# A change to a kernel

A Trainium2 kernel in raw Bass. Each change is traced through the code before it is run; then its result is given, and at the end why.

## The inputs

From the reference program:

~~~python
D_MODEL = 1024
BATCH = 1
SEQ = 256
DEPTH = 1
N_MEM = 256
EPS = 1e-6
GLA_HEADS = 4
GLA_DK = D_MODEL // (2 * GLA_HEADS)
GLA_DV = D_MODEL // GLA_HEADS
GLA_RANK = 16
GLA_GATE_NORM = 16.0
GLA_CHUNK = 64
DSA_HEADS = 8
DSA_KV_HEADS = 2
DSA_HD = D_MODEL // DSA_HEADS
IDX_HEADS = 8
IDX_DIM = 64
TOPK_MAX = 256
Q_BLOCK = 128
REL_BUCKETS = 32
REL_MAX_DIST = 128
X_HEADS = 4
X_HD = D_MODEL // X_HEADS
N_BRANCH = 3
SPLIT_SIZES = (
    GLA_HEADS * GLA_DK,
    GLA_HEADS * GLA_DK,
    GLA_HEADS * GLA_DV,
    GLA_RANK,
    GLA_HEADS * GLA_DV,
    DSA_HEADS * DSA_HD,
    DSA_KV_HEADS * DSA_HD,
    DSA_KV_HEADS * DSA_HD,
    IDX_HEADS * IDX_DIM,
    IDX_DIM,
    IDX_HEADS,
    DSA_HEADS * DSA_HD,
    X_HEADS * X_HD,
    X_HEADS * X_HD,
    N_BRANCH * D_MODEL,
)
W_IN_COLS = 11352
NORM_EPS = 1e-6
GDN_HEADS = 4
GDN_HEAD_DIM = 128
GDN_WIDTH = GDN_HEADS * GDN_HEAD_DIM
GDN_CONV = 4
GDN_CHUNK = 64
NSA_HEADS = 8
NSA_KV_GROUPS = 2
NSA_HEAD_DIM = 64
def setup_inputs(seed=0):
    out = dict(first_inputs(seed))
    for name, value in second_inputs(seed + 1).items():
        if name != "x":
            out[name + "_2"] = value
    return out
def setup_inputs(seed=0):
    import zlib
    import numpy as np
    out = dict(_drawn_inputs(seed))
    spreads = {}
    factors = {'g_mem': 8.0,
     'mix_norm_gain_2': 6.759,
     'gdn_out_norm_gain_2': 8.0,
     'cmp_pos_k_2': 64.0,
     'cmp_pos_v_2': 64.0,
     'ffn_norm_gain_2': 16.561,
     'b_gla_a': 4.151,
     'g_gla': 3.576}
    for name, (base, spread) in spreads.items():
        noise = np.random.default_rng([zlib.crc32(name.encode()), seed]).standard_normal(out[name].shape)
        drawn = base * np.exp(spread * noise) if base else spread * noise
        out[name] = jnp.asarray(drawn.astype(out[name].dtype))
    for name, factor in factors.items():
        out[name] = (out[name] * factor).astype(out[name].dtype)
    return out
~~~

## The kernel

This version passes the check below. Parts that the changes do not touch are left out, as marked.

~~~python
import math
from contextlib import ExitStack
import numpy as np
import concourse.bass as bass
from concourse import mybir
D = 1024
S = 256
KT = D // 128
TT = S // 128
H1, DK, DV, RANK = 4, 128, 256, 16
CH = 64
NCH = S // CH
# ... lines 13 to 21 left out
FT = FFN // 128
# ... lines 23 to 34 left out
    at = 0
# ... lines 36 to 45 left out
    def put(name, value, rows=128):
        at, width = CONST[name]
# ... lines 48 to 102 left out
def build(nc, A, consts, out):
# ... lines 104 to 108 left out
    mm = nc.tensor.matmul
# ... lines 110 to 114 left out
    with ctx:
# ... lines 116 to 141 left out
        prob_at, probT_at, tnh_at = region(3 * 512), region(3 * 512), region(2 * 512)
# ... lines 143 to 182 left out
        def flat(off, n, rows=128):
            assert off + n <= ARENA
            return arena[0:rows, off:off + n]
# ... lines 186 to 194 left out
        ident = const("ident")
# ... lines 196 to 209 left out
        sumsq, rstd, neg_max, p_sum, p_inv, var = (stat[:, 16 * i:16 * i + 16] for i in range(6))
        decay1 = stat[:, 96:112]
        prob, probT = tiled(prob_at, 3, 512), tiled(probT_at, 3, 512)
        nprobT = [flat(probT_at + 384 * i, 384) for i in range(4)]
# ... lines 214 to 218 left out
        state = (flat(xq_at, 1024), flat(xq_at + 1024, 1024), flat(mk_at + 1024, 1024))
        k_d = tiled(mk_at, 4, S)
        kt_tok, expo_last = tiled(mv_at, 8, 128), flat(mv_at + 1024, 1024)
        gq, gk = tiled(gq_at, 4, S), tiled(gk_at, 4, S)
        toep = tiled(gq_at, DH, 256)
        gv = tiled(gv_at, TT, D)
# ... lines 225 to 237 left out
        attT = tiled(relu_at, 8, 128)
# ... lines 239 to 241 left out
        raw, cv, ns = tiled(raw_at, 12, S + 3), tiled(cv_at, 12, S), tiled(ns_at, 8, S)
        v_tok, z2 = tiled(v_tok_at, TT, S), tiled(z2_at, 4, S)
# ... lines 244 to 247 left out
        pcT = flat(xres_at, 8 * S, 16)
# ... lines 249 to 261 left out
        kcT, vcn = flat(kcT_at, 16), flat(vcn_at, 128, 16)
# ... lines 263 to 269 left out
        def piece(w, c0, n, at=0, k0=0, k1=None):
# ... lines 271 to 326 left out
        for c in range(2):
            for q, k0 in enumerate(range(0, FT, 4)):
# ... lines 329 to 343 left out
        def full(name):
            n = turns[name]
            return bank_full[n % 8], n // 8 + 1
        def read(name):
            n = turns[name]
            return bank_read[n % 8], n // 8 + 1
        def bank_of(name):
            return banks[turns[name] % 8]
        merge_slots = [(kind, b, c) for c in range(2) for b in (0, 2) for kind in ("sg", "bo")]
        merge_slots += [(kind, 1, c) for c in range(2) for kind in ("sg", "bo")]
        def index_heads(t, j):
# ... lines 355 to 360 stand in the diff
            loads = [0] * NSLOT
            def open_bank(name):
                n = len(turns)
                turns[name] = n
                if n >= 8:
                    pe.wait_ge(bank_read[n % 8], n // 8)
                return banks[n % 8]
            def done(name, ins):
                ins.then_inc(full(name)[0], 1)
                splits_by[name] = len(splits)
# ... lines 371 to 536 left out
            for j in range(2):
                bank = open_bank(f"ax{j}")
                for hh in range(2):
                    h = 2 * j + hh
                    ins = mm(bank[:, 256 * hh:256 * hh + 256], w_up[:, 128 * h:128 * h + 128], gaT,
# ... lines 542 to 555 left out
            for j in range(TT):
                bank = open_bank(f"at{j}")
                for h in range(H1):
                    ins = mm(bank[:, 128 * h:128 * h + 128], k_d[:, h, 128 * j:128 * j + 128],
                             gq[:, h, 128 * j:128 * j + 128], start=True, stop=True)
                done(f"at{j}", ins)
            pe.wait_ge(signal("gla_kt"), 1)
            for j in range(TT):
                bank = open_bank(f"kt{j}")
                for h in range(H1):
                    ins = nc.tensor.transpose(bank[:, 128 * h:128 * h + 128], gk[:, h, 128 * j:128 * j + 128], ident)
# ... lines 567 to 598 stand in the diff
            for h in range(H1):
                pe.wait_ge(*read(f"og{h}"))
                bank = open_bank(f"yt{h}")
                for c in range(2):
                    for t in range(TT):
                        at = 256 * h + 128 * c
                        ins = nc.tensor.transpose(bank[:, 256 * c + 128 * t:256 * c + 128 * t + 128],
                                                  g_out[:, t, at:at + 128], ident)
                done(f"yt{h}", ins)
            def causal_logits(name, qT, kT_, r):
# ... lines 609 to 618 stand in the diff
                for hh in range(2):
                    h = 2 * j + hh
                    g = h // 4
                    pe.wait_ge(*read(f"dp{h}"))
                    o = bank[:, 256 * hh:256 * hh + 256]
                    mm(o, dv[:, 0, 128 * g:128 * g + 128], probT[:, h % 3, 0:256], start=True, stop=True)
                    ins = mm(o[:, 128:256], dv[:, 1, 128 * g:128 * g + 128], probT[:, h % 3, 256:384],
                             start=False, stop=True, skip_group_check=True)
# ... lines 627 to 630 left out
            def transpose_wide(tag, src, columns):
                for j in columns:
                    pe.wait_ge(signal(f"rows_{tag}"), j // 2 + 1)
                    bank = open_bank(f"T{tag}{j}")
                    for kk in range(2):
                        for t in range(TT):
                            k = 2 * j + kk
                            ins = nc.tensor.transpose(bank[:, 256 * kk + 128 * t:256 * kk + 128 * t + 128],
                                                      src[:, t, 128 * k:128 * k + 128], ident)
# ... lines 640 to 646 stand in the diff
                if s < DH:
                    causal_logits(f"dl{s}", dq[:, s, :], dk[:, s // 4, :], (0, 128))
                if kind == "bo":
# ... lines 650 to 670 left out
            for q in range(2):
                for i in range(KT):
                    s = slice(4 * q, 4 * q + 4)
# ... lines 674 to 744 left out
            for kv in range(2):
                pe.wait_ge(*read(f"sh{kv}"))
# ... lines 747 to 749 left out
            unit_used["w1k"] = unit_used["w1v"] = full("hid")
            pe.wait_ge(*read("rb3"))
            for t in range(TT):
                bank = open_bank(f"kk{t}")
                for h in range(4):
                    ins = nc.tensor.transpose(bank[:, 128 * h:128 * h + 128], cv[:, 4 + h, 128 * t:128 * t + 128], ident)
                done(f"kk{t}", ins)
            for t in range(TT):
                bank = open_bank(f"vt{t}")
                for h in range(4):
                    ins = nc.tensor.transpose(bank[:, 128 * h:128 * h + 128], cv[:, 8 + h, 128 * t:128 * t + 128], ident)
                done(f"vt{t}", ins)
            for name, a in (("kg", 4), ("qg", 0)):
                for t in range(TT):
                    bank = open_bank(f"{name}{t}")
                    for h in range(4):
                        ins = mm(bank[:, 128 * h:128 * h + 128], cv[:, 4 + h, 128 * t:128 * t + 128],
# ... lines 767 to 771 left out
            for g in range(2):
                mm(bank[64 * g:64 * g + 64, 0:15], w2k, hid[:, 15 * g:15 * g + 15], start=True, stop=True)
            for g in range(2):
                ins = mm(bank[0:15, 64 + 64 * g:128 + 64 * g], hid[:, 32 + 15 * g:47 + 15 * g], w2v, start=True, stop=True)
# ... lines 776 to 788 stand in the diff
                for h in range(4):
                    ins = nc.tensor.transpose(bank[:, 128 * h:128 * h + 128], nAm[0][:, 4 * t + h, :], ident)
                done(f"t0{t}", ins)
            def level(n):
                pe.wait_ge(signal("level_mask"), n + 1)
                for t in range(TT):
                    pe.wait_ge(*read(f"{'t0' if n == 1 else 'xt' + str(n - 1)}{t}"))
                    bank = open_bank(f"lz{n}{t}")
                    for h in range(4):
                        ins = mm(bank[:, 128 * h:128 * h + 128], nAm[n % 2][:, 4 * t + h, :], TmT[:, 4 * t + h, :],
                                 start=True, stop=True)
                    done(f"lz{n}{t}", ins)
            def level_end(n):
                for t in range(TT):
                    pe.wait_ge(*read(f"lz{n}{t}"))
                    if n < 5:
                        bank = open_bank(f"xx{n}{t}")
                        for h in range(4):
                            ins = mm(bank[:, 128 * h:128 * h + 128], zst[:, 4 * t + h, :], Tm[:, 4 * t + h, :],
                                     start=True, stop=True)
                        done(f"xx{n}{t}", ins)
                    bank = open_bank(f"xt{n}{t}")
                    for h in range(4):
# ... lines 812 to 837 stand in the diff
            wide_tokens("ma0", h_parts)
            level_end(1)
            pe.wait_ge(signal("cprob"), 1)
            for j in range(4):
                bank = open_bank(f"cp{j}")
                for hh in range(2):
                    for t in range(TT):
                        ins = nc.tensor.transpose(bank[0:15, 256 * hh + 128 * t:256 * hh + 128 * t + 128],
                                                  pc[:, t, 16 * (2 * j + hh):16 * (2 * j + hh) + 15], ident)
# ... lines 847 to 857 left out
            nsa_logits(0)
            nsa_logits(1)
            level_end(5)
            for t in range(TT):
                pe.wait_ge(*read(f"xt5{t}"))
                bank = open_bank(f"u{t}")
                for h in range(4):
                    ins = mm(bank[:, 128 * h:128 * h + 128], TmT[:, 4 * t + h, :], vb[:, 4 * t + h, :], start=True, stop=True)
                done(f"u{t}", ins)
                bank = open_bank(f"wt{t}")
                for h in range(4):
                    ins = mm(bank[:, 128 * h:128 * h + 128], kbe[:, 4 * t + h, :], TmT[:, 4 * t + h, :], start=True, stop=True)
                done(f"wt{t}", ins)
            def gdn_chunk(c):
                t, r = c // 2, 64 * (c % 2)
                if c > 0:
# ... lines 874 to 876 left out
                    for h in range(4):
                        ins = mm(bank[r:r + 64, 128 * h:128 * h + 128], wT[:, 4 * t + h, r:r + 64],
                                 gstate[c - 1][:, 128 * h:128 * h + 128], start=True, stop=True)
                    done(f"ws{c}", ins)
            def gdn_state(c):
                t, r = c // 2, 64 * (c % 2)
                pe.wait_ge(*((signal("v_new"), 1) if c == 0 else read(f"ws{c}")))
                bank = open_bank(f"gs{c}")
                for h in range(4):
                    ins = mm(bank[:, 128 * h:128 * h + 128], kdt[r:r + 64, 4 * t + h, :], v_new[r:r + 64, 4 * t + h, :],
# ... lines 887 to 894 stand in the diff
            nsa_step(0)
            gdn_state(0)
            nsa_step(1)
# ... lines 898 to 910 left out
            for t in range(TT):
                bank = open_bank(f"gd{t}")
                for h in range(4):
                    o = bank[:, 128 * h:128 * h + 128]
                    mm(o, qkT[:, 4 * t + h, :], v_new[:, 4 * t + h, :], start=True, stop=True)
                    for c in (2 * t, 2 * t + 1):
                        if c > 0:
                            r = 64 * (c % 2)
                            ins = mm(o[r:r + 64, :], egc[:, h, 64 * c:64 * c + 64],
                                     gstate[c - 1][:, 128 * h:128 * h + 128], start=False, stop=True,
                                     skip_group_check=True)
# ... lines 922 to 962 left out
            for c in range(2):
                for t in range(TT):
                    open_bank(f"wd{c}{t}")
                for q, k0 in enumerate(range(0, FT, 4)):
                    k1 = min(k0 + 4, FT)
                    if c == 0:
                        if q == 1:
                            ffn_transposes(FT // 2 - 1)
                        pe.wait_ge(*read(f"fT{k1 // 2 - 1}"))
# ... lines 972 to 980 left out
        def _(sp):
            for t in range(TT):
                sp.dma_start(xres[:, t, :], A["x"][0, 128 * t:128 * t + 128, :]).then_inc(signal(f"x_in{t}"), 16)
            sp.dma_start(ident, consts[:, 0:128]).then_inc(signal("ident_in"), 16)
            for i, name in enumerate(order):
# ... lines 986 to 1019 left out
                if name == "zd3":
                    sp.wait_ge(*full("og3"))
                    sp.wait_ge(*full("kt1"))
# ... lines 1023 to 1026 left out
                if name == "sg11b":
                    sp.wait_ge(*full("do3"))
# ... lines 1029 to 1037 left out
                if name == "w2o0a":
                    sp.wait_ge(*full("no3"))
# ... lines 1040 to 1063 left out
        def _(sc):
# ... lines 1065 to 1071 left out
            def squares(tag, src, col, t, wait):
                sc.wait_ge(*wait)
                act(probT[:, 0:2, :].rearrange("p a b -> p (a b)"), src[:, t, :], ACT.Square,
                    accum_out=sumsq[:, col + t:col + t + 1]).then_inc(signal(f"sumsq_{tag}"), 1)
# ... lines 1076 to 1088 left out
            def bank_ready(name):
                highs(splits_by[name] + 2)
                sc.wait_ge(*full(name))
            def bank_reader(name):
                return bank_read[turns[name] % 8]
            def copy(name, dst, src=None, scale=None, inc=None):
                bank_ready(name)
                src = bank_of(name)[:, :] if src is None else src
                act(dst, src, ACT.Copy, scale=1.0 if scale is None else scale).then_inc(inc or bank_reader(name), 1)
            def high_of_transposed(tag, hi):
                for j in range(4):
                    sc.wait_ge(*full(f"T{tag}{j}"))
                    for kk in range(2):
                        k = 2 * j + kk
                        ins = act(hi[:, k, :], bank_of(f"T{tag}{j}")[:, 256 * kk:256 * kk + 256], ACT.Copy,
                                  scale=gain[tag][:, k:k + 1])
# ... lines 1105 to 1112 left out
            def tanh(user, src, bank=None, wait=None, inc=None, n=512):
# ... lines 1114 to 1121 left out
                act(tnh[:, i % 2, 0:n], src, ACT.Tanh, scale=0.5).then_inc(inc or signal("tanh_done"), 1)
# ... lines 1123 to 1155 left out
            def cross_exp(h):
                highs(splits_by[f"xl{h}"] + 2)
                sc.wait_ge(signal("xmax"), h + 1)
                if h == 3:
                    sc.wait_ge(*full("xp0"))
                for t in range(TT):
                    ins = act(prob[:, h % 3, 256 * t:256 * t + 256], bank_of(f"xl{h}")[:, 256 * t:256 * t + 256],
                              ACT.Exp, bias=neg_max[:, 2 * h + t:2 * h + t + 1], scale=256 ** -0.5,
                              accum_out=p_sum[:, 2 * h + t:2 * h + t + 1])
                ins.then_inc(bank_reader(f"xl{h}"), 1)
            def cross_copy(h):
                if h == 3:
                    sc.wait_ge(*full("xo0"))
# ... lines 1169 to 1180 left out
            sc.wait_ge(*full("xl3"))
# ... lines 1182 to 1189 left out
            act(expo, expo, ACT.Ln, bias=1.0).then_inc(signal("gate_ln"), 1)
# ... lines 1191 to 1194 left out
            act(cumlog, expo, ACT.Exp, scale=1 / 16).then_inc(signal("gate_exp"), 1)
            act(k_d, expo, ACT.Exp, scale=-1 / 16).then_inc(signal("gate_exp"), 1)
# ... lines 1197 to 1201 left out
            act(expo_last, expo_last, ACT.Exp, scale=1 / 16).then_inc(signal("gate_exp"), 1)
# ... lines 1203 to 1206 left out
            for j in range(TT):
                copy(f"kt{j}", kt_tok[:, 4 * j:4 * j + 4, :].rearrange("p a b -> p (a b)"))
            for j in range(4):
                bank_tanh(f"zg{j}")
            for h in range(H1):
                bank_ready(f"og{h}")
                for t in range(TT):
                    ins = act(probT[:, 2, 0:256], bank_of(f"og{h}")[:, 256 * t:256 * t + 256], ACT.Square,
                              accum_out=sumsq[:, 8 + 2 * h + t:9 + 2 * h + t])
# ... lines 1216 to 1228 left out
                sc.wait_ge(*read(f"yt{j}"))
                branch_high(0, j, zg)
            def causal_exp(pre, i):
# ... lines 1232 to 1239 stand in the diff
                    bank_ready(f"T{tag}{j}")
                    act(pair(hi, j), bank_of(f"T{tag}{j}")[:, :], ACT.Copy, scale=0.5).then_inc(signal(f"high_{tag}"), 1)
            for s, (kind, b, c) in enumerate(merge_slots):
                if s < DH:
                    causal_exp("d", s)
# ... lines 1245 to 1251 left out
                if 1 <= s <= DH:
                    i = s - 1
                    if i >= 3:
                        sc.wait_ge(*full(f"do{(i - 3) // 2}"))
                    sc.wait_ge(*full(f"dp{i}"))
                    act(probT[:, i % 3, 0:384], bank_of(f"dp{i}")[:, 0:384], ACT.Copy).then_inc(bank_reader(f"dp{i}"), 1)
# ... lines 1258 to 1276 left out
            act(row_beta, bank_of("ba")[0:4, 0:256], ACT.Tanh, scale=0.5).then_inc(signal("beta_tanh"), 1)
# ... lines 1278 to 1280 left out
            act(row_b, row_b, ACT.Ln, bias=1.0).then_inc(signal("alpha_ln"), 1)
# ... lines 1282 to 1286 left out
            act(row_b, row_gc, ACT.Exp).then_inc(signal("row_exp"), 1)
            act(row_last, row_last, ACT.Exp).then_inc(signal("row_exp"), 1)
# ... lines 1289 to 1301 left out
            for j in range(4):
                act(pair(sq, j), pair(cv, j), ACT.Square, scale=0.5).then_inc(signal("squares"), 1)
            for j in range(2):
                bank_tanh(f"z{j}")
            for j in range(2):
                bank_ready(f"gb{j}")
                act(pair(egc, j), bank_of(f"gb{j}")[:, :], ACT.Exp).then_inc(signal("egc"), 1)
# ... lines 1309 to 1311 left out
            act(pc[:, :, 0:30], hb, ACT.Tanh, scale=0.5).then_inc(signal("hid_tanh"), 1)
            sc.wait_ge(signal("d_min"), 1)
            act(qkT, qkT, ACT.Exp).then_inc(signal("d_exp"), 1)
            act(nA, nA, ACT.Exp, scale=-1.0).then_inc(signal("d_exp"), 1)
            bank_ready("kcv")
            act(kcT[:, 0:15], bank_of("kcv")[:, 0:15], ACT.Copy, scale=0.5)
            act(vcn[0:15, :], bank_of("kcv")[0:15, 64:192], ACT.Copy, scale=0.5).then_inc(bank_read[turns["kcv"] % 8], 1)
            sc.wait_ge(signal("cmax"), 1)
            pcv = pc.rearrange("p t (h n) -> p (t h) n", n=16)[:, :, 0:15]
            act(pcv, pcv, ACT.Exp).then_inc(signal("cexp"), 1)
# ... lines 1322 to 1324 left out
            def merge_gate(name):
                dst, c = (ma, mb)[name[1] == "b"], int(name[2])
                for t in range(TT):
                    title = f"{name}{t}"
                    bank_ready(title)
                    act(dst[:, t, 512 * c:512 * c + 512], bank_of(title)[:, :], ACT.Tanh, scale=0.5)\
                        .then_inc(bank_reader(title), 1)
            def nsa_copy(i):
                if i >= 4:
                    sc.wait_ge(*full(f"no{(i - 4) // 4}"))
                copy(f"np{i}", nprobT[i % 4], bank_of(f"np{i}")[:, 0:384])
            level_copy(1)
            merge_gate("ma0")
            for j in range(4):
                copy(f"cp{j}", pcT[0:15, 512 * j:512 * j + 512], bank_of(f"cp{j}")[0:15, :])
            level_copy(2)
            merge_gate("ma1")
            level_copy(3)
            merge_gate("mb0")
            level_copy(4)
            merge_gate("mb1")
            level_copy(5)
            causal_exp("n", 0)
            causal_exp("n", 1)
            for t in range(TT):
                if t == 0:
                    sc.wait_ge(*full("xt51"))
                copy(f"u{t}", u_tok[:, 4 * t:4 * t + 4, :].rearrange("p a b -> p (a b)"))
                copy(f"wt{t}", wT[:, 4 * t:4 * t + 4, :].rearrange("p a b -> p (a b)"))
            for i in range(16):
                if i + 2 < 16:
                    causal_exp("n", i + 2)
                nsa_copy(i)
                if i % 4 == 3:
                    copy(f"no{i // 4}", oT_hi[:, i // 4, :], bank_of(f"no{i // 4}")[:, 0:256], inc=signal("oT_high"))
                if i == 6:
                    for t in range(TT):
                        bank_ready(f"gd{t}")
                        for h in range(4):
                            ins = act(tnh[:, 0, 0:128], bank_of(f"gd{t}")[:, 128 * h:128 * h + 128], ACT.Square,
                                      accum_out=sumsq[:, 8 + 4 * t + h:9 + 4 * t + h])
                            if 4 * t + h < 7:
                                step(ins)
                    ins.then_inc(signal("sumsq_d"), 1)
            for j in range(2):
                sc.wait_ge(*read(f"gt{j}"))
                act(pair(z2_hi, j), pair(z2, j), ACT.Copy).then_inc(signal("z2_high"), 1)
            high_of_rows("2", m2_hi, range(4))
            highs(splits_by["w2o11"] + 2)
            for t in range(TT):
# ... lines 1375 to 1389 left out
        def _(gp):
            step = stepper(gp, "pool_step")
            step(gp.memset(mhalf, -0.5))
            def rsqrt_mean(tag, col, n, width, count=1):
                gp.wait_ge(signal(f"sumsq_{tag}"), count)
                step(nc.gpsimd.tensor_scalar(var[:, col:col + n], sumsq[:, col:col + n], 1 / width, EPS, ALU.mult, ALU.add))
# ... lines 1396 to 1402 left out
            gp.memset(attT, 0.0).then_inc(signal("att_zero"), 1)
# ... lines 1404 to 1424 left out
            for i, (name, a, n) in enumerate((("r0", 0, 2), ("r1", 2, 1), ("r2", 4, 2), ("r3", 6, 2))):
                gp.wait_ge(*full(name))
                cosb = const("cos").unsqueeze(1).broadcast_to([128, n, S])
                nc.gpsimd.tensor_tensor(ns[:, a:a + n, :], ns[:, a:a + n, :], cosb, ALU.mult).then_inc(signal("rope_cos"), 1)
# ... lines 1429 to 1434 left out
            def level_mask(n):
                if n >= 2:
                    gp.wait_ge(*full(f"lz{n - 2}1" if n > 2 else "t01"))
# ... lines 1438 to 1454 left out
        def _(ve):
# ... lines 1456 to 1472 left out
            def bank_ready(name):
                lows(splits_by[name] + 2)
                ve.wait_ge(*full(name))
# ... lines 1476 to 1499 left out
            def twice_silu(name, dst):
# ... lines 1501 to 1504 left out
                stt(dst, tnh[:, i % 2, :], 1.0, bank_of(name)[:, :], ALU.add, ALU.mult).then_inc(reader(name), 1)
            ve.wait_ge(*full("par0"))
# ... lines 1507 to 1573 left out
            tt_(pen, pen, diag3, ALU.add).then_inc(signal("pen_ready"), 1)
# ... lines 1575 to 1622 left out
            for c in range(NCH - 1):
                for j in range(2):
                    bank_ready(f"kv{c}{j}")
                    for hh in range(2):
                        h = 2 * j + hh
                        s = slice(256 * h, 256 * h + 256)
                        src = bank_of(f"kv{c}{j}")[:, 256 * hh:256 * hh + 256]
                        if c == 0:
                            ins = nc.vector.tensor_copy(state[0][:, s], src)
                        else:
                            ins = stt(state[c][:, s], state[c - 1][:, s], decay1[:, 4 * h + c:4 * h + c + 1], src,
                                      ALU.mult, ALU.add)
                    ins.then_inc(reader(f"kv{c}{j}"), 1)
                    ve.wait_ge(*read(f"kv{c}{j}"))
            twice_silu("zg2", pair(zg, 2))
            twice_silu("zg3", pair(zg, 3))
            for h in range(H1):
                bank_ready(f"og{h}")
                ve.wait_ge(signal("rstd_g"), h + 1)
                for t in range(TT):
                    ins = tsc(g_out[:, t, 256 * h:256 * h + 256], bank_of(f"og{h}")[:, 256 * t:256 * t + 256],
                              rstd[:, 8 + 2 * h + t:9 + 2 * h + t], None, ALU.mult)
                ins.then_inc(reader(f"og{h}"), 1)
            for j in range(4):
                twice_silu(f"zd{j}", pair(zd, j))
            for h in range(H1):
                bank_ready(f"yt{h}")
                for c in range(2):
                    ins = stt(zg[:, 2 * h + c, :], bank_of(f"yt{h}")[:, 256 * c:256 * c + 256], g_gla_half[:, c:c + 1],
                              zg[:, 2 * h + c, :], ALU.mult, ALU.mult)
                ins.then_inc(reader(f"yt{h}"), 1)
# ... lines 1654 to 1664 stand in the diff
                ve.wait_ge(*full(f"do{j}"))
                stt(pair(zd, j), bank_of(f"do{j}")[:, :], 0.5, pair(zd, j), ALU.mult, ALU.mult).then_inc(reader(f"do{j}"), 1)
            def causal_norm(pre, i, gate=None):
                ve.wait_ge(signal(pre + "exp"), i + 1)
                c = 2 * (i % 8)
                step(nc.vector.reciprocal(p_inv[:, c:c + 2], p_sum[:, c:c + 2]))
# ... lines 1671 to 1677 stand in the diff
            for b, src in ((2, zx), (0, zg)):
                for j in range(4):
                    low_of_pair(b, j, src)
            def merge(b, c):
                for t in range(TT):
# ... lines 1683 to 1685 left out
                    ve.wait_ge(*full(name))
                    ve.wait_ge(*read(f"sg{b}{c}{t}"))
                    ins = stt(dst, tnh[:, tanh_users.index(name) % 2, :], 1.0, bank_of(name)[:, :], ALU.add, ALU.mult)
                    ins.then_inc(reader(name), 1)
                    if b > 0:
                        ve.wait_ge(*read(name))
                        ins = tt_(whole, whole, dst, ALU.add)
# ... lines 1693 to 1696 left out
            for s, (kind, b, c) in enumerate(merge_slots):
# ... lines 1698 to 1720 left out
            for t in range(TT):
                r = rstd_of("wo", 4, t)
                step(stt(xn[:, t, :], xn[:, t, :], r, g_post, ALU.mult, ALU.mult))
                tt_(xres[:, t, :], xres[:, t, :], xn[:, t, :], ALU.add).then_inc(signal("x_mid"), 1)
# ... lines 1725 to 1729 left out
            tsc(row_a, bank_of("ba")[0:4, 256:512], dt_bias, None, ALU.add).then_inc(reader("ba"), 1)
# ... lines 1731 to 1744 left out
            def silu_of(j):
# ... lines 1746 to 1748 left out
                stt(pair(cv, j), tnh[:, i % 2, :], 1.0, pair(cv, j), ALU.add, ALU.mult).then_inc(signal("silu_done"), 1)
# ... lines 1750 to 1768 left out
            for i, (name, a, n) in enumerate((("r0", 0, 2), ("r1", 2, 1), ("r2", 4, 2), ("r3", 6, 2))):
# ... lines 1770 to 1776 left out
                tt_(ns[:, a:a + n, :], ns[:, a:a + n, :], tmp, ALU.add).then_inc(signal("rope_done"), 1)
            for j in range(2):
                twice_silu(f"z{j}", pair(z2, j))
            for kv in range(2):
# ... lines 1781 to 1789 left out
                ins.then_inc(reader(f"sh{kv}"), 1)
            bank_ready("ss")
            tsc(norm_cols, bank_of("ss")[:, 0:16], EPS, None, ALU.add).then_inc(reader("ss"), 1)
# ... lines 1793 to 1826 left out
            ve.wait_ge(*full("vt1"))
# ... lines 1828 to 1842 left out
            for g in range(2):
# ... lines 1844 to 1849 left out
                ins.then_inc(reader(f"cs{g}"), 1)
# ... lines 1851 to 1854 left out
            step(nc.vector.reduce_max(neg_max, pcv, X))
            tt_(pcv, pcv, per_head(neg_max), ALU.subtract).then_inc(signal("cmax"), 1)
            ib = ident.unsqueeze(1).broadcast_to([128, 8, 128])
            ve.wait_ge(signal("level_mask"), 1)
            tt_(Tm, nAm[0], ib, ALU.add).then_inc(signal("T_start"), 1)
            for t in range(TT):
                bank_ready(f"t0{t}")
                tt_(TmT[:, 4 * t:4 * t + 4, :], by_head(f"t0{t}"), ident.unsqueeze(1).broadcast_to([128, 4, 128]), ALU.add)\
                    .then_inc(reader(f"t0{t}"), 1)
            ve.wait_ge(signal("cexp"), 1)
            step(nc.vector.reduce_sum(p_sum, pcv, X))
            step(nc.vector.reciprocal(p_inv, p_sum))
# ... lines 1867 to 1874 left out
            def level_add(n):
                for t in range(TT):
                    s = slice(4 * t, 4 * t + 4)
                    bank_ready(f"xt{n}{t}")
                    if n < 5:
                        tt_(Tm[:, s, :], Tm[:, s, :], by_head(f"xx{n}{t}"), ALU.add).then_inc(reader(f"xx{n}{t}"), 1)
                    tt_(TmT[:, s, :], TmT[:, s, :], by_head(f"xt{n}{t}"), ALU.add).then_inc(reader(f"xt{n}{t}"), 1)
# ... lines 1882 to 1888 stand in the diff
            nsa_scores(0)
            nsa_scores(1)
            level_add(5)
            nsa_norm(0)
            def chunk_new(c):
                t, r = c // 2, slice(64 * (c % 2), 64 * (c % 2) + 64)
                s = slice(4 * t, 4 * t + 4)
                if c == 0:
# ... lines 1897 to 1903 left out
            def chunk_state(c):
                bank_ready(f"gs{c}")
                for h in range(4):
                    s = slice(128 * h, 128 * h + 128)
# ... lines 1908 to 1910 left out
                    else:
                        ins = stt(gstate[c][:, s], gstate[c - 1][:, s], decay1[:, 4 * h + c:4 * h + c + 1], src,
                                  ALU.mult, ALU.add)
                ins.then_inc(reader(f"gs{c}"), 1)
            def low_of_out(r):
                ve.wait_ge(signal("oT_high"), r + 1)
                tt_(oT_lo[:, r, :], bank_of(f"no{r}")[:, 0:256], oT_hi[:, r, :].bitcast(F), ALU.subtract)\
                    .then_inc(reader(f"no{r}"), 1)
            ve.wait_ge(signal("q_decayed"), 1)
            chunk_new(0)
            for i in range(16):
                if i + 2 < 16:
                    nsa_scores(i + 2)
                if i + 1 < 16:
                    nsa_norm(i + 1)
                if i >= 4 and i % 4 == 0:
                    low_of_out(i // 4 - 1)
                if i in (0, 2, 4):
                    chunk_state(i // 2)
                if i in (1, 3, 5):
                    chunk_new((i + 1) // 2)
                if i == 6:
                    ve.wait_ge(signal("rstd_d"), 1)
                    for t in range(TT):
                        s = slice(4 * t, 4 * t + 4)
                        rb = rstd[:, 8 + 4 * t:12 + 4 * t].unsqueeze(2).broadcast_to([128, 4, 128])
                        tt_(nA[:, s, :], by_head(f"gd{t}"), rb, ALU.mult).then_inc(reader(f"gd{t}"), 1)
            low_of_out(3)
            for j in range(2):
                bank_ready(f"gt{j}")
                stt(pair(z2, j), bank_of(f"gt{j}")[:, :], g_gdn_half, pair(z2, j), ALU.mult, ALU.mult)\
                    .then_inc(reader(f"gt{j}"), 1)
            for j in range(2):
                ve.wait_ge(signal("z2_high"), j + 1)
                tt_(pair(z2_lo, j), pair(z2, j), pair(z2_hi, j).bitcast(F), ALU.subtract).then_inc(signal("z2_split"), 1)
            for c in range(2):
                for name, g in (("bg", ma), ("bn", mb)):
                    for t in range(TT):
# ... lines 1949 to 1951 left out
                        stt(v, v, 1.0, bank_of(title)[:, :], ALU.add, ALU.mult).then_inc(reader(title), 1)
                ve.wait_ge(*read(f"bn{c}1"))
                tt_(ma[:, :, 512 * c:512 * c + 512], ma[:, :, 512 * c:512 * c + 512], mb[:, :, 512 * c:512 * c + 512], ALU.add)\
# ... lines 1955 to 1958 left out
            for c in range(2):
                for t in range(TT):
# ... lines 1961 to 1963 left out
                    tt_(v, v, bank_of(title)[:, :], ALU.add).then_inc(reader(title), 1)
# ... lines 1965 to 1986 left out
            for c in range(2):
                for t in range(TT):
                    bank_ready(f"wd{c}{t}")
                    v = xres[:, t, 512 * c:512 * c + 512]
                    tt_(v, v, bank_of(f"wd{c}{t}")[:, :], ALU.add).then_inc(reader(f"wd{c}{t}"), 1)
# ... lines 1992 to 2011 left out
~~~

## The check

Each version is built for the chip and then run in the instruction-level simulator with its race detector on. The run must end, and the outputs must be finite and agree with the reference within bounds. A version can fail by a data race, a semaphore race, a deadlock, NaN or inf, wrong values, a read of memory that it has not written, or a refusal by the build. The simulator fills memory that was never written with NaN and refuses most reads of bytes that still belong to an earlier tile.

## Change 1, to the kernel above

~~~diff
--- before.py
+++ after.py
@@ -355,6 +355,11 @@
             if t == 0:
                 return [2 * hh + j for hh in range(4)]
             return [4 * (j // 2) + j % 2 + 2 * hh for hh in range(2)]
+        def sparse_prob(h):
+            return prob[:, h % 3, 0:384]
+        def nsa_prob(i):
+            return flat(prob_at + 384 * (i % 4), 384)
+        causal_rows = {"d": (sparse_prob, 3), "n": (nsa_prob, 4)}
         block = ctx.enter_context(nc.Block())
         @block.tensor
         def _(pe):
@@ -567,32 +572,33 @@
                 done(f"kt{j}", ins)
             project_channels("zg0", h_parts)
             project_channels("zg1", h_parts)
-            for c in range(NCH - 1):
-                r = 64 * (c % 2)
-                pe.wait_ge(*read(f"kt{c // 2}"))
+            for t, chunks in enumerate(((0, 1), (2,))):
+                pe.wait_ge(*read(f"kt{t}"))
                 for j in range(2):
-                    bank = open_bank(f"kv{c}{j}")
+                    for c in chunks:
+                        open_bank(f"kv{c}{j}")
                     for hh in range(2):
                         h = 2 * j + hh
-                        ins = mm(bank[:, 256 * hh:256 * hh + 256], kt_tok[r:r + 64, 4 * (c // 2) + h, :],
-                                 gv[r:r + 64, c // 2, 256 * h:256 * h + 256], start=True, stop=True)
-                    done(f"kv{c}{j}", ins)
+                        for c in chunks:
+                            r = 64 * (c % 2)
+                            ins = mm(bank_of(f"kv{c}{j}")[:, 256 * hh:256 * hh + 256], kt_tok[r:r + 64, 4 * t + h, :],
+                                     gv[r:r + 64, t, 256 * h:256 * h + 256], start=True, stop=True)
+                            if hh == 1:
+                                done(f"kv{c}{j}", ins)
             project_channels("zg2", h_parts)
             project_channels("zg3", h_parts)
+            pe.wait_ge(*read("at1"))
             for h in range(H1):
-                if h == 0:
-                    pe.wait_ge(*read("at1"))
-                    pe.wait_ge(*read("kv21"))
                 bank = open_bank(f"og{h}")
                 for t in range(TT):
-                    o = bank[:, 256 * t:256 * t + 256]
-                    mm(o, attT[:, 4 * t + h, :], gv[:, t, 256 * h:256 * h + 256], start=True, stop=True)
-                    for c in (2 * t, 2 * t + 1):
-                        if c > 0:
-                            r = 64 * (c % 2)
-                            ins = mm(o[r:r + 64, :], gq[:, h, 64 * c:64 * c + 64],
-                                     state[c - 1][:, 256 * h:256 * h + 256], start=False, stop=True,
-                                     skip_group_check=True)
+                    mm(bank[:, 256 * t:256 * t + 256], attT[:, 4 * t + h, :], gv[:, t, 256 * h:256 * h + 256],
+                       start=True, stop=True)
+            pe.wait_ge(*read("kv21"))
+            for h in range(H1):
+                for c in range(1, NCH):
+                    r, a = 64 * (c % 2), 256 * (c // 2)
+                    ins = mm(bank_of(f"og{h}")[r:r + 64, a:a + 256], gq[:, h, 64 * c:64 * c + 64],
+                             state[c - 1][:, 256 * h:256 * h + 256], start=False, stop=True, skip_group_check=True)
                 done(f"og{h}", ins)
             for j in range(4):
                 project_channels(f"zd{j}", h_parts)
@@ -609,10 +615,10 @@
                 bank = open_bank(name)
                 mm(bank[:, 0:128], qT[r[0]:r[1], 0:128], kT_[r[0]:r[1], 0:128], start=True, stop=True)
                 done(name, mm(bank[:, 128:384], qT[r[0]:r[1], 128:256], kT_[r[0]:r[1], :], start=True, stop=True))
-            def causal_transposes(name, i):
+            def causal_transposes(name, rows):
                 bank = open_bank(name)
-                for a, b in ((0, 0), (128, 128), (256, 256)):
-                    ins = nc.tensor.transpose(bank[:, b:b + 128], prob[:, i, a:a + 128], ident)
+                for a in (0, 128, 256):
+                    ins = nc.tensor.transpose(bank[:, a:a + 128], rows[:, a:a + 128], ident)
                 done(name, ins)
             def sparse_out(j):
                 bank = open_bank(f"do{j}")
@@ -640,7 +646,7 @@
                     done(f"T{tag}{j}", ins)
             def sparse_transposes(h):
                 pe.wait_ge(signal("dprob"), h + 1)
-                causal_transposes(f"dp{h}", h % 3)
+                causal_transposes(f"dp{h}", sparse_prob(h))
             def branch_ready(b, n):
                 pe.wait_ge(signal(f"y{b}_split"), n)
             for s, (kind, b, c) in enumerate(merge_slots):
@@ -776,13 +782,15 @@
             done("kcv", ins)
             pe.wait_ge(*read("kcv"))
             for g in range(2):
-                bank = open_bank(f"cs{g}")
-                for t in range(TT):
-                    for r in range(4):
-                        at = 64 * t + 16 * r
-                        ins = mm(bank[:, at:at + 15], ns[64 * g:64 * g + 64, 4 + r, 128 * t:128 * t + 128],
+                open_bank(f"cs{g}")
+            for t in range(TT):
+                for r in range(4):
+                    at = 64 * t + 16 * r
+                    for g in range(2):
+                        ins = mm(bank_of(f"cs{g}")[:, at:at + 15], ns[64 * g:64 * g + 64, 4 + r, 128 * t:128 * t + 128],
                                  kcT[64 * g:64 * g + 64, 0:15], start=True, stop=True)
-                done(f"cs{g}", ins)
+                        if t == TT - 1 and r == 3:
+                            done(f"cs{g}", ins)
             pe.wait_ge(signal("level_mask"), 1)
             for t in range(TT):
                 bank = open_bank(f"t0{t}")
@@ -812,26 +820,35 @@
                         ins = mm(bank[:, 128 * h:128 * h + 128], Tm[:, 4 * t + h, :], zst[:, 4 * t + h, :],
                                  start=True, stop=True)
                     done(f"xt{n}{t}", ins)
-            def nsa_logits(i):
-                h, b = i // 2, i % 2
-                r, g = h // 2, h % 2
-                causal_logits(f"nl{i}", ns[:, 4 + r, :], ns[:, 1 + b, :], (64 * g, 64 * g + 64))
+            def nsa_logits(p):
+                r, b = p // 2, p % 2
+                for g in range(2):
+                    open_bank(f"nl{2 * p + g}")
+                for a, e, q0, k1 in ((0, 128, 0, 128), (128, 384, 128, 256)):
+                    for g in range(2):
+                        i, half = 2 * p + g, slice(64 * g, 64 * g + 64)
+                        ins = mm(bank_of(f"nl{i}")[:, a:e], ns[half, 4 + r, q0:q0 + 128], ns[half, 1 + b, 0:k1],
+                                 start=True, stop=True)
+                        if e == 384:
+                            done(f"nl{i}", ins)
             def nsa_transposes(i):
                 pe.wait_ge(signal("nprob"), i + 1)
-                causal_transposes(f"np{i}", i % 3)
+                causal_transposes(f"np{i}", nsa_prob(i))
             def nsa_out(r):
                 bank = open_bank(f"no{r}")
+                outs = [bank[64 * g:64 * g + 64, 0:256] for g in range(2)]
+                for b in range(2):
+                    for q in range(2):
+                        for g in range(2):
+                            i = 4 * r + 2 * b + g
+                            v0 = 128 * b + 64 * g
+                            if q == 0:
+                                pe.wait_ge(*read(f"np{i}"))
+                            mm(outs[g][:, 128 * q:256], v_tok[:, q, v0:v0 + 64],
+                               nprobT[i % 4][:, 256 * q:256 + 128 * q], start=b == 0 and q == 0, stop=False,
+                               skip_group_check=True)
                 for g in range(2):
-                    o = bank[64 * g:64 * g + 64, 0:256]
-                    for b in range(2):
-                        i = 2 * (2 * r + g) + b
-                        v0 = 128 * b + 64 * g
-                        pT = nprobT[i % 4]
-                        pe.wait_ge(*read(f"np{i}"))
-                        mm(o, v_tok[:, 0, v0:v0 + 64], pT[:, 0:256], start=b == 0, stop=False, skip_group_check=True)
-                        mm(o[:, 128:256], v_tok[:, 1, v0:v0 + 64], pT[:, 256:384], start=False, stop=False,
-                           skip_group_check=True)
-                    ins = mm(o, vcn[0:15, 64 * g:64 * g + 64], pcT[0:15, 256 * (4 * g + r):256 * (4 * g + r) + 256],
+                    ins = mm(outs[g], vcn[0:15, 64 * g:64 * g + 64], pcT[0:15, 256 * (4 * g + r):256 * (4 * g + r) + 256],
                              start=False, stop=True, skip_group_check=True)
                 done(f"no{r}", ins)
             level(1)
@@ -887,8 +904,8 @@
                              start=True, stop=True)
                 done(f"gs{c}", ins)
             def nsa_step(i):
-                if i + 2 < 16:
-                    nsa_logits(i + 2)
+                if i % 2 == 0 and i // 2 + 2 < 8:
+                    nsa_logits(i // 2 + 2)
                 nsa_transposes(i)
                 if i % 4 == 3:
                     nsa_out(i // 4)
@@ -1232,8 +1249,8 @@
                 sc.wait_ge(*read(f"{pre}l{i}"))
                 for t, (a, b) in enumerate(((0, 128), (128, 384))):
                     c = 2 * (i % 8) + t
-                    ins = act(prob[:, i % 3, a:b], prob[:, i % 3, a:b], ACT.Exp, bias=neg_max[:, c:c + 1], scale=-1.0,
-                              accum_out=p_sum[:, c:c + 1])
+                    v = causal_rows[pre][0](i)[:, a:b]
+                    ins = act(v, v, ACT.Exp, bias=neg_max[:, c:c + 1], scale=-1.0, accum_out=p_sum[:, c:c + 1])
                 ins.then_inc(signal(pre + "exp"), 1)
             def high_of_rows(tag, hi, columns):
                 for j in columns:
@@ -1654,11 +1671,12 @@
             def causal_scores(pre, i, scale, add):
                 name = f"{pre}l{i}"
                 bank_ready(name)
-                if i >= 3:
-                    ve.wait_ge(*full(f"{pre}p{i - 3}"))
+                rows, slots = causal_rows[pre]
+                if i >= slots:
+                    ve.wait_ge(*full(f"{pre}p{i - slots}"))
                 c = 2 * (i % 8)
                 for t, (a, b) in enumerate(((0, 128), (128, 384))):
-                    ins = nc.vector.tensor_tensor_reduce(prob[:, i % 3, a:b], bank_of(name)[:, a:b], add[:, a:b], -scale, 3e38,
+                    ins = nc.vector.tensor_tensor_reduce(rows(i)[:, a:b], bank_of(name)[:, a:b], add[:, a:b], -scale, 3e38,
                                                          ALU.add, ALU.min, accum_out=neg_max[:, c + t:c + t + 1])
                 ins.then_inc(reader(name), 1)
             def sparse_gate(j):
@@ -1671,7 +1689,7 @@
                 if gate is not None:
                     step(tt_(p_inv[:, c:c + 2], p_inv[:, c:c + 2], gate, ALU.mult))
                 for t, (a, b) in enumerate(((0, 128), (128, 384))):
-                    v = prob[:, i % 3, a:b]
+                    v = causal_rows[pre][0](i)[:, a:b]
                     ins = tsc(v, v, p_inv[:, c + t:c + t + 1], None, ALU.mult)
                 ins.then_inc(signal(pre + "prob"), 1)
             lows(splits_by["zd3"] + 2)
@@ -1882,7 +1900,7 @@
             def nsa_scores(i):
                 causal_scores("n", i, 64 ** -0.5, diag3)
             def nsa_norm(i):
-                r, g, b = i // 4, (i // 2) % 2, i % 2
+                r, b, g = i // 4, (i // 2) % 2, i % 2
                 causal_norm("n", i, gate_tok[:, :, 3 * (4 * g + r) + 1 + b])
             for n in range(1, 5):
                 level_add(n)
~~~

### Trace

1. The hunks in order:
   - The helpers `sparse_prob` (512-wide stride, 3 slots), `nsa_prob` (384-wide stride, 4 slots) and `causal_rows` are new.
   - The GLA `kv` matmuls open two banks per `j` and alternate chunks 0 and 1. The `og` loop is split: first all `attT` products for four banks, then all `state` products.
   - `causal_transposes` takes the rows instead of a slot; `sparse_transposes` follows.
   - The `cs0` and `cs1` banks are both opened first and interleaved over `g`.
   - `nsa_logits` takes a pair index `p` and opens two banks. `nsa_out` interleaves `g` and uses head order i = 4r+2b+g.
   - `nsa_step` issues a pair of logits on even `i`.
   - `causal_exp`, `causal_scores` and `causal_norm` use `causal_rows`; the slot wait becomes `i >= slots`. `nsa_norm` is re-indexed.

2. Helpers. `region(3 * 512)` is 1536 columns, and four `nsa_prob` slots end at 384·3+384 = 1536. The fit is exact. Slot reuse: `causal_scores("n", 4)` waits for `full("np0")`, the transposes that read slot 0. For "d", `slots` is 3 and nothing changes. At the phase change `sparse_gate` waits on `full(f"do{j}")`, which PE reaches only after the sparse transposes have read `prob`. That closes it for sparse rows.

3. `kv`. The turns are kv00, kv10, kv01, kv11, kv20, kv21. VectorE reads kv00, kv01, kv10, kv11, kv20, kv21. Does the different order block anything? The six banks are distinct, each has its own `bank_full`/`bank_read`, and no reader waits for anything after them. For c = 1 the rows are 64..127 and the bank is not that of c = 0, so the two row tiles never share a bank. `done` fires on `hh == 1` for each chunk. Clean.

4. `og`. For h = 0 the bank now receives:
   - `mm(bank[:, 0:256], attT[:, 0, :], ..., start=True)`;
   - `mm(bank[:, 256:512], attT[:, 4, :], ..., start=True)`;
   - after `pe.wait_ge(*read("kv21"))`, c = 1 into rows 64:128, columns 0:256, `start=False`.
   
   Is the first product still marked written when c = 1 adds to it? The Trainium skill's PSUM page says that a first-in-group matmul clears the written-bits of the whole 2 KiB bank over the quadrants it writes, not just its own columns. The second start writes all 128 partitions, so it clears the bits of columns 0:256. The c = 1 product finds them clear and overwrites. Tokens 64..127 lose their intra-chunk term in every GLA head. The old loop issued c = 1 before the t = 1 start, so it added. Chunks 2 and 3 still add, since their columns were set by the last start. This is a wrong value, finite, and it does not stop the run.

5. Waiting in `og`. If zg0 has turn a, then kv00..kv21 take a+2..a+7, zg2 and zg3 a+8 and a+9, and og0..og3 a+10..a+13, taking `project_channels` as one bank per name. og0..og3 then wait for reads of kv00, kv10, kv01, kv11. VectorE makes these without needing `og`. No cycle here.

6. `cs`. Two banks, partitions 0:64 for g = 0 and 64:128 for g = 1, `done` at t = 1, r = 3. Every product starts its own columns and nothing accumulates later, so cleared bits do not matter. Clean.

7. Indices of the NSA change. For p = 1: r = 0, b = 1, i = 2 and 3. `nsa_norm(3)` gives r = 0, b = 1, g = 1, and `nsa_out(0)` uses i = 0+2+1 = 3 with v0 = 128+64. The gate and `pcT` both use 4g+r. The starts in `nsa_out` occur once per `g`, on quadrants 0-1 and 2-3, with all 256 columns covered at q = 0. Consistent.

8. Bank turns of `nsa_logits`. The printed PE order is `nsa_logits(0)`, `nsa_logits(1)`, `level_end(5)`, the u/wt loop, then (after definitions) `nsa_step(0)`. Let nl0 have turn m:
   - nl0 m, nl1 m+1, nl2 m+2, nl3 m+3;
   - xt50 m+4, xt51 m+5 (for n = 5 no `xx` bank is opened);
   - u0 m+6, wt0 m+7, u1 m+8, wt1 m+9;
   - `nsa_step(0)`: 0 % 2 == 0 and 0 // 2 + 2 = 2 < 8, so `nsa_logits(2)` opens nl4 at m+10 and nl5 at m+11.
   
   `open_bank` does `pe.wait_ge(bank_read[n % 8], n // 8)`, so u1 needs nl0 read, wt1 needs nl1, nl4 needs nl2 and nl5 needs nl3. Both opens stand before the first matmul of the pair.

9. When does VectorE read nl3? The reads are in `causal_scores`, `ins.then_inc(reader(name), 1)`. VectorE runs `nsa_scores(0)`, `nsa_scores(1)`, `level_add(5)`, `nsa_norm(0)`, `chunk_new(0)`, then the loop:
   - i = 0: `nsa_scores(2)`, `nsa_norm(1)`, then `if i in (0, 2, 4): chunk_state(i // 2)`, that is `chunk_state(0)`;
   - i = 1: `nsa_scores(3)`.
   
   So nl3 is read only after `chunk_state(0)`, whose first line `bank_ready("gs0")` waits for `full("gs0")`.

10. Who fills gs0? Only `gdn_state(0)`, and PE's order is `nsa_step(0)`, `gdn_state(0)`, `nsa_step(1)`. PE stands inside `nsa_step(0)` at the open of nl5, waiting for the read of nl3. VectorE stands at `chunk_state(0)`, waiting for gs0, before the read of nl3. Could another increment meet PE's wait? Bank (m+3) % 8 is counted once per turn by the reader of that turn, and its last turn was nl3; no other printed line supplies that count. Each engine passes its waits in order, so neither moves. In the old code `nsa_step(0)` opened only nl2 at that point, and with two logits issued ahead instead of four the turn eight back was already read without gs0.

11. Remaining places before the stop. ScalarE does `causal_exp("n", 0)` and `causal_exp("n", 1)`, which need nl0 and nl1 reads; u and wt copies follow. These complete and release nothing PE needs at nl5. No data race precedes it: scores 0, 1 and 2 go to different 384-column slots, and `causal_norm` waits for the exponentials of its own slot.

12. Weighing. Two faults are certain: the cleared written-bits in `og` (wrong values for tokens 64..127) and the cycle PE nl5 → nl3 read → gs0 → PE. The cycle holds on every schedule and keeps the run from ending, so no output is ever compared. The forecast is a deadlock, with the `og` sums as the second fault behind it.

Verdict before the run: it deadlocks (chance of passing: 2 in 100).

### Result

The version deadlocked.

~~~text
DeadlockException: Deadlock detected!
simulate(): machine quiescent with 55 timeline(s) still parked — deadlock:
  core 0 I-4387: parked on SemWait { wait: SyncWait { sync_type: semaphore, id: 108, ant_name: Some("bank_read0"), wait_mode: sem_ge_imm, wait_value: Some(30), wait_reg: None }, receive_overhead_ns: 29 }
  core 0 I-6076: parked on SemWait { wait: SyncWait { sync_type: semaphore, id: 106, ant_name: Some("bank_full6"), wait_mode: sem_ge_imm, wait_value: Some(35), wait_reg: None }, receive_overhead_ns: 0 }
  core 0 I-6969: parked on SemWait { wait: SyncWait { sync_type: semaphore, id: 101, ant_name: Some("bank_full1"), wait_mode: sem_ge_imm, wait_value: Some(31), wait_reg: None }, receive_overhead_ns: 8 }
[cut]
~~~

## Why change 1 failed

Another version passed the same check. Against the failing version:

~~~diff
--- before.py
+++ after.py
@@ -592,7 +592,7 @@
                 bank = open_bank(f"og{h}")
                 for t in range(TT):
                     mm(bank[:, 256 * t:256 * t + 256], attT[:, 4 * t + h, :], gv[:, t, 256 * h:256 * h + 256],
-                       start=True, stop=True)
+                       start=t == 0, stop=False, skip_group_check=True)
             pe.wait_ge(*read("kv21"))
             for h in range(H1):
                 for c in range(1, NCH):
@@ -1361,16 +1361,14 @@
             level_copy(4)
             merge_gate("mb1")
             level_copy(5)
-            causal_exp("n", 0)
-            causal_exp("n", 1)
+            for i in range(4):
+                causal_exp("n", i)
             for t in range(TT):
                 if t == 0:
                     sc.wait_ge(*full("xt51"))
                 copy(f"u{t}", u_tok[:, 4 * t:4 * t + 4, :].rearrange("p a b -> p (a b)"))
                 copy(f"wt{t}", wT[:, 4 * t:4 * t + 4, :].rearrange("p a b -> p (a b)"))
             for i in range(16):
-                if i + 2 < 16:
-                    causal_exp("n", i + 2)
                 nsa_copy(i)
                 if i % 4 == 3:
                     copy(f"no{i // 4}", oT_hi[:, i // 4, :], bank_of(f"no{i // 4}")[:, 0:256], inc=signal("oT_high"))
@@ -1383,6 +1381,8 @@
                             if 4 * t + h < 7:
                                 step(ins)
                     ins.then_inc(signal("sumsq_d"), 1)
+                if i + 4 < 16:
+                    causal_exp("n", i + 4)
             for j in range(2):
                 sc.wait_ge(*read(f"gt{j}"))
                 act(pair(z2_hi, j), pair(z2, j), ACT.Copy).then_inc(signal("z2_high"), 1)
@@ -1904,8 +1904,8 @@
                 causal_norm("n", i, gate_tok[:, :, 3 * (4 * g + r) + 1 + b])
             for n in range(1, 5):
                 level_add(n)
-            nsa_scores(0)
-            nsa_scores(1)
+            for i in range(4):
+                nsa_scores(i)
             level_add(5)
             nsa_norm(0)
             def chunk_new(c):
@@ -1937,8 +1937,6 @@
             ve.wait_ge(signal("q_decayed"), 1)
             chunk_new(0)
             for i in range(16):
-                if i + 2 < 16:
-                    nsa_scores(i + 2)
                 if i + 1 < 16:
                     nsa_norm(i + 1)
                 if i >= 4 and i % 4 == 0:
@@ -1953,6 +1951,8 @@
                         s = slice(4 * t, 4 * t + 4)
                         rb = rstd[:, 8 + 4 * t:12 + 4 * t].unsqueeze(2).broadcast_to([128, 4, 128])
                         tt_(nA[:, s, :], by_head(f"gd{t}"), rb, ALU.mult).then_inc(reader(f"gd{t}"), 1)
+                if i + 4 < 16:
+                    nsa_scores(i + 4)
             low_of_out(3)
             for j in range(2):
                 bank_ready(f"gt{j}")
~~~

The rule comes from the code: `open_bank` makes PE wait until the turn eight back has been read.

The message's `bank_read0` >= 30 asks that turn 232 be read, which is what the open of turn 240 waits for. Likely these are nl5 and nl3. From nl0 at 229, nl3 is 232, xt50 and xt51 are 233 and 234, u and wt take 235 to 238, and nl4, nl5 are 239, 240. That makes np0 241, which fits the parked `bank_full1` >= 31: likely ScalarE in `nsa_copy(0)`.

VectorE reads nl3 only in `nsa_scores(3)` at i = 1, after `chunk_state(0)` at i = 0. That waits for gs0, and `gdn_state(0)` stands after `nsa_step(0)` on PE. In the visible part of the message no VectorE wait on gs0 (turn 242, `bank_full2`) appears; the list is cut.

Before the change, `nsa_step(0)` opened only nl2 there, whose turn eight back was nl0, already read without gs0.

The repair runs `for i in range(4): nsa_scores(i)` before `level_add(5)`, drops the `nsa_scores(i + 2)` of the loop, and puts `nsa_scores(i + 4)` at its end. The cycle is gone, not silenced.

A chip would hang too: the waits are in the program, and the Trainium skill's page on debugging hangs names unsatisfiable semaphore waits as a cause.

The trace in hindsight. Steps 8 to 10 decided it: nl5 needs nl3, nl3 needs `chunk_state(0)`, and that needs gs0. Read as above, the message gives the turn count left symbolic in step 8: m = 229 puts nl5 at 240.

Step 11 stopped short of ScalarE's own halt: after `causal_exp("n", 2)` it likely parks at np0.

The second fault, step 4, is not shown by the run, since the deadlock came before any output was compared. Its rule is the Trainium skill's PSUM page on written-bits. The passing version lacks that fault: `start=t == 0` clears once, before any product that must be kept.

Step 5 took one bank per `project_channels` name, whose body is left out. Step 10 passed over the left-out helper `lows` inside `bank_ready`.

To carry over. When a change makes one engine open more rotating banks ahead, recount which earlier turn each open waits for, and check that the reader of that turn does not first wait for something the opening engine issues later.
